# A change to a kernel

A Trainium2 kernel in raw Bass. Each change is traced through the code before it is run; then its result is given, and at the end why.

## The inputs

From the reference program:

~~~python
D_MODEL = 1024
BATCH = 1
SEQ = 512
DEPTH = 2
GRID_W = 64
CTX_LEN = 256
ATTN_HEADS = 4
ATTN_HEAD_DIM = 64
ATTN_V_DIM = 2 * ATTN_HEAD_DIM
ATTN_WIDTH = ATTN_HEADS * ATTN_V_DIM
QK_WIDTH = ATTN_HEADS * 2 * ATTN_HEAD_DIM
POOL_WINDOWS = (2, 4, 8, 16)
POOL_WIDTH = D_MODEL // 4
POOL_GROUP = POOL_WIDTH // len(POOL_WINDOWS)
CONV_WIDTH = D_MODEL // 4
CONV_KERNEL = 31
CONV_PAD = CONV_KERNEL // 2
MIX_WIDTH = ATTN_WIDTH + POOL_WIDTH + CONV_WIDTH
IN_WIDTH = 2 * QK_WIDTH + ATTN_WIDTH + POOL_WIDTH + 2 * CONV_WIDTH
SPLITS = (QK_WIDTH, 2 * QK_WIDTH, 2 * QK_WIDTH + ATTN_WIDTH,
          2 * QK_WIDTH + ATTN_WIDTH + POOL_WIDTH,
          2 * QK_WIDTH + ATTN_WIDTH + POOL_WIDTH + CONV_WIDTH)
FFN_HIDDEN = ((8 * D_MODEL + 3 * 256 - 1) // (3 * 256)) * 256
ROPE_THETA = 10000.0
EPS = 1e-6
BLOCK_Q = 128
DEPTH_2 = 1
V_HEAD_DIM = 128
QK_NOPE_DIM = 128
QK_ROPE_DIM = 64
Q_LORA_RANK = 256
KV_LORA_RANK = 256
MLA_HEADS = D_MODEL // (2 * V_HEAD_DIM)
def setup_inputs(seed=0):
    out = dict(first_inputs(seed))
    for name, value in second_inputs(seed + 1).items():
        if name != "x":
            out[name + "_2"] = value
    return out
def setup_inputs(seed=0):
    import zlib
    import numpy as np
    out = dict(_drawn_inputs(seed))
    spreads = {}
    factors = {'b_mod': 3.061,
     'norm1_g': 8.0,
     'q_norm_g': 8.0,
     'k_norm_g': 8.0,
     'lambda_q1': 6.71,
     'lambda_k1': 8.0,
     'lambda_q2': 27.064,
     'lambda_k2': 2.846,
     'subln_g': 46.277,
     'pool_scale': 8.0,
     'conv_dw_b': 64.0,
     'conv_ln_g': 64.0,
     'conv_ln_b': 64.0,
     'norm2_g': 6.446,
     'ctx_2': 6.376,
     'c_ctx_2': 2.701,
     'b_mod_2': 2.929,
     'g_norm_mix_2': 4.187,
     'g_norm_ffn_2': 16.298,
     'g_q_norm_2': 24.841,
     'w_uq_2': 3.503,
     'g_kv_norm_2': 24.499,
     'lb_fwd_2': 8.0,
     'lb_bwd_2': 8.0,
     'g_hgrn_norm_2': 44.445}
    for name, (base, spread) in spreads.items():
        noise = np.random.default_rng([zlib.crc32(name.encode()), seed]).standard_normal(out[name].shape)
        drawn = base * np.exp(spread * noise) if base else spread * noise
        out[name] = __import__('jax').numpy.asarray(drawn.astype(out[name].dtype))
    for name, factor in factors.items():
        out[name] = (out[name] * factor).astype(out[name].dtype)
    return out
~~~

## The kernel

This version passes the check below. Parts that the changes do not touch are left out, as marked.

~~~python
import math
from contextlib import ExitStack
import numpy as np
import concourse.bass as bass
from concourse import mybir
F32 = mybir.dt.float32
F32R = mybir.dt.float32r
I32 = mybir.dt.int32
ALU = mybir.AluOpType
ACT = mybir.ActivationFunctionType
AXX = mybir.AxisListType.X
P = 128
D = 1024
KD = D // P
LAT, CTX = 512, 256
TOK = LAT + CTX
GRID_W = 64
EPS = 1e-6
THETA = 10000.0
HEADS = 4
DH = 64
# ... lines 22 to 26 left out
POOL_LAT, POOL_CTX = WPAD, 3 * WPAD + LAT
CONV_W = PAD + LAT + PAD + CTX + PAD
CONV_LAT, CONV_CTX = PAD, 2 * PAD + LAT
# ... lines 30 to 32 left out
CHUNK = 64
NCH = TOK // CHUNK
NCH_LAT = LAT // CHUNK
LAMBDA_INIT = [0.8 - 0.6 * math.exp(-0.3 * l) for l in range(2)]
# ... lines 37 to 40 left out
C_ID, C_ONE, C_BLK, C_SWA, C_SWB, C_MF, C_MB, C_INVI, C_INVE, C_EPS, C_N = (
    0, 128, 256, 384, 512, 640, 768, 896, 898, 930, 932)
def constants():
# ... lines 44 to 50 left out
    same = i[:, None] // CHUNK == i[None] // CHUNK
    c[:, C_MF:C_MF + P] = same & (i[:, None] <= i[None])
    c[:, C_MB:C_MB + P] = same & (i[:, None] >= i[None])
    for t in range(2):
        for half in range(2):
            w = WINDOWS[2 * t + half]
            rows = slice(64 * half, 64 * half + 64)
# ... lines 58 to 64 left out
    row, col = (tok // GRID_W).astype(np.float32), (tok % GRID_W).astype(np.float32)
# ... lines 66 to 78 left out
def program(nc, a, out, layers=3):
    n_in = (10, 10, 14)
    base_in, base_out, base_ffn = [], [], []
    n = 0
    for l in range(3):
        base_in.append(n)
# ... lines 85 to 87 left out
    blocks_used = n if layers == 3 else base_in[layers]
    tok_all = (TOK, LAT, LAT)
    parts = [[(0, LAT), (LAT, CTX)] if t == TOK else [(0, LAT)] for t in tok_all]
    units = []
# ... lines 92 to 105 stand in the diff
    def place(pairs, blocks):
        for m, n in zip(pairs, blocks):
            pair_in_block[n] = m
            pair_order.append(m)
    place([(0, 4), (0, 5), (0, 6)], [base_in[0] + b for b in (1, 4, 7)])
# ... lines 111 to 148 left out
        return sum(w for _, w in in_pieces(l, b))
    ctx = ExitStack()
    with ctx:
        def sb(name, shape, dt=F32, scope=ctx):
            return scope.enter_context(nc.sbuf_tensor(name, shape, dt))
        def sem(name):
            return ctx.enter_context(nc.semaphore(name))
# ... lines 156 to 161 left out
        lam = sb("lam", [P, 2])
        lam_exp = sb("lam_exp", [P, 4])
# ... lines 164 to 166 left out
        gscale = sb("gscale", [P, KD, 2])
        mod_bias = sb("mod_bias", [P, 2, 256])
        mod_ctx = sb("mod_ctx", [P, 2, 256])
# ... lines 170 to 183 stand in the diff
            k_gate = sb("k_gate", [P, 2, HEADS, TOK], F32, s)
        with ExitStack() as s:
            k_nope = sb("k_nope", [P, HEADS, TOK], F32, s)
            q_nope = sb("q_nope", [P, HEADS, LAT], F32, s)
            q_rope = sb("q_rope", [P, 2, LAT], F32, s)
# ... lines 189 to 194 stand in the diff
            probs_t = sb("probs_t", [P, TOK // P, LAT], F32, s)
        with ExitStack() as s:
            g_buf = sb("g_buf", [P, 6144], F32, s)
        with ExitStack() as s:
# ... lines 199 to 201 left out
        with ExitStack() as s:
            y_out = sb("y_out", [P, LAT // P, D], F32, s)
        h_lo = sb("h_lo", [P, KD, TOK], F32R)
        with ExitStack() as s:
# ... lines 206 to 212 left out
        with ExitStack() as s:
            sq = sb("sq", [P, 2, TOK], F32, s)
            n_wide = sb("n_wide", [P, TOK // P, P], F32, s)
# ... lines 216 to 221 stand in the diff
            u_pool = sb("u_pool", [P, 2, POOL_W], F32, s)
            u_conv = sb("u_conv", [P, 2, CONV_W], F32, s)
            with ExitStack() as s2:
                conv_acc = sb("conv_acc", [P, 2, CONV_W - 2 * PAD], F32, s2)
        with ExitStack() as s:
# ... lines 227 to 262 left out
        ps = ctx.enter_context(nc.psum_tensor("ps", [P, 4096], F32))
        ident = const[:, C_ID:C_ID + P]
        ones = const[:, C_ONE:C_ONE + P]
        eps = const[:, C_EPS:C_EPS + 1]
# ... lines 267 to 277 left out
        psum_free = [sem("psum_free0"), sem("psum_free1")]
# ... lines 279 to 281 left out
        p_sq, p_ss, p_std, p_inv, p_spread, p_turned, p_swap, p_rot, p_done = (
            sem("p_sq"), sem("p_ss"), sem("p_std"), sem("p_inv"), sem("p_spread"), sem("p_turned"),
# ... lines 284 to 290 stand in the diff
        m_inv, m_spread, m_turned, c_inv, c_spread, c_turned = (sem("m_inv"), sem("m_spread"), sem("m_turned"),
                                                                sem("c_inv"), sem("c_spread"), sem("c_turned"))
# ... lines 293 to 312 left out
        def ffn_blocks(l):
            b, g0 = base_ffn[l], 0
# ... lines 315 to 348 left out
        def _(sp):
# ... lines 350 to 388 left out
            def load_swap(l, j):
                n = base_in[l] + 4 + j
                sp.wait_ge(psum_free[n % 2], n // 2 + 1)
                if l or j >= 2:
                    sp.wait_ge(p_rot, 4 * l + j - 1 if j >= 2 else 4 * l)
# ... lines 394 to 396 left out
            def load_in(l, b):
# ... lines 398 to 402 left out
                to = raw[:, s, 0:KD * w].rearrange("p (k n) -> p k n", n=w)
                pieces = in_pieces(l, b)
                at = 0
                for first, width in pieces:
                    src = w_in[l][:, first:first + width].rearrange("(k p) n -> p k n", p=P)
                    if len(pieces) == 2:
                        sp.dma_start(to[:, :, at:at + width], src).then_inc(w_landed[s], 16)
                    else:
                        sp.dma_start(to[:, 0:4, :], src[:, 0:4, :]).then_inc(w_landed[s], 16)
                        sp.dma_start(to[:, 4:8, :], src[:, 4:8, :]).then_inc(w_landed[s], 16)
                    at += width
            def load_cols(n, s, weights, cols, k):
                sp.wait_ge(lo_ready, n - 1)
                to = raw[:, s, 0:k * 256].rearrange("p (k n) -> p k n", n=256)
                src = weights[:, cols].rearrange("(k p) n -> p k n", p=P)
                sp.dma_start(to[:, 0:k // 2, :], src[:, 0:k // 2, :]).then_inc(w_landed[s], 16)
                sp.dma_start(to[:, k // 2:k, :], src[:, k // 2:k, :]).then_inc(w_landed[s], 16)
# ... lines 420 to 429 left out
            for l in range(layers):
# ... lines 431 to 436 left out
                for b in range(4):
# ... lines 438 to 448 left out
                    if l == 1 and layers == 3 and b == 1:
                        sp.wait_ge(gemm_done, base_in[1] + 10)
# ... lines 451 to 464 left out
                for b_up, b_down, g0, g in ffn_blocks(l):
                    for i in range(g):
# ... lines 467 to 469 left out
                        to = raw[:, s, :].rearrange("p (k n) -> p k n", n=256)
# ... lines 471 to 486 left out
        SUM_AT, SUM_C = 3072, 3584
        def token_columns(pe, at, square, tiles, first, last):
            for j in range(tiles):
                ins = pe.matmul(ps[:, at + j:at + j + 1], square[:, P * j:P * j + P], ones[:, 0:1],
                                start=first and j == 0, stop=last, skip_group_check=True)
            return ins
        def turn_wide(pe, at, wide, tiles):
            for j in range(tiles):
                ins = pe.transpose(ps[:, at + P * j:at + P * j + P], wide[:, P * j:P * j + P], ident)
            return ins
        def spread(engine, to, root, tiles):
            to, root = to.rearrange("p (j f) -> p j f", f=P), root.unsqueeze(2).to_broadcast([P, tiles, P])
# ... lines 499 to 505 stand in the diff
        def pv_number(l, u):
            return pv_base[l] + sum(v["last"] for v in units[l][:u])
        def score_at(l, u, c):
            return 1024 * ((comps[l] * u + c) % 3)
        def turn_steps(v):
            return [(0, 4), (4, 6)] if v["nk"] == TOK else [(0, 2)]
        def turn_number(l, u):
            return sum(len(turn_steps(v)) for k in range(l) for v in units[k]) + sum(len(turn_steps(v)) for v in units[l][:u])
        def attention_pe(pe, l, scores, values):
# ... lines 515 to 527 left out
            def turn(u, step):
                if step >= len(turn_steps(us[u])):
                    return
                if step == 0:
                    pe.wait_ge(at_a, unit_base[l] + u + 1)
                if turn_number(l, u) + step:
                    pe.wait_ge(at_copied, turn_number(l, u) + step)
                first, end = turn_steps(us[u])[step]
# ... lines 536 to 539 left out
            def times_v(u):
                if not us[u]["last"]:
                    return
                j, nk = pv_number(l, u), us[u]["nk"] // P
                pe.wait_ge(at_copied, turn_number(l, u + 1))
                if j > pv_base[l]:
                    pe.wait_ge(at_saved, j)
                gw = us[u]["gw"]
# ... lines 548 to 550 left out
                ins.then_inc(at_pv, 1)
# ... lines 552 to 565 left out
        def attention_act(act, l, output, saved=None):
            us, nc_ = units[l], comps[l]
            def exponentials(u, c):
# ... lines 569 to 573 left out
                act.activation(probs[:, u % 2, c, 0:v["nk"]], ps[:, at:at + v["nk"]], ACT.Exp,
                               bias=small[:, u % 2, c:c + 1], accum_out=small[:, u % 2, 2 + c:3 + c],
                               scale=qk_root[:, v["h"], v["q"] // P, c:c + 1] if l < 2 else 1.0).then_inc(at_exp, 1)
            def copy_turned(u, step):
# ... lines 578 to 580 left out
                if us[u]["i"] == 0 and step == 0 and pv_number(l, u) > pv_base[l]:
                    act.wait_ge(at_pv, pv_number(l, u))
# ... lines 583 to 586 left out
            def save(u):
                if us[u]["last"]:
                    act.wait_ge(at_pv, pv_number(l, u) + 1)
                    act.activation(output(us[u]), ps[:, PV_AT:PV_AT + us[u]["gw"]], ACT.Copy).then_inc(at_saved, 1)
                    if saved and (u + 1 == len(us) or us[u + 1]["h"] != us[u]["h"]):
                        act.wait_ge(at_saved, pv_number(l, u) + 1)
# ... lines 593 to 606 left out
        def attention_dve(dve, l, link, background):
            us, nc_ = units[l], comps[l]
            def combine(u):
                nk = us[u]["nk"]
                e0, sm = probs[:, u % 2, 0, 0:nk], small[:, u % 2, :]
                dve.wait_ge(at_exp, comp_base[l] + nc_ * (u + 1))
                link(dve.reciprocal(sm[:, 4:4 + nc_], sm[:, 2:2 + nc_]))
                if nc_ == 2:
                    e1 = probs[:, u % 2, 1, 0:nk]
                    link(dve.tensor_scalar(e1, e1, sm[:, 5:6], lam[:, l:l + 1], ALU.mult, ALU.mult))
                    ins = dve.scalar_tensor_tensor(e0, e0, sm[:, 4:5], e1, ALU.mult, ALU.subtract)
                else:
                    ins = dve.tensor_scalar(e0, e0, sm[:, 4:5], None, ALU.mult)
                ins.then_inc(at_a, 1)
            for u, v in enumerate(us):
                for c in range(nc_):
                    dve.wait_ge(at_s, comp_base[l] + nc_ * u + c + 1)
                    at = score_at(l, u, c)
                    top = small[:, u % 2, c:c + 1]
                    ins = dve.tensor_reduce(top, ps[:, at:at + v["nk"]], AXX, ALU.max, negate=True)
                    if l < 2:
                        link(ins)
                        ins = dve.tensor_tensor(top, top, qk_root[:, v["h"], v["q"] // P, c:c + 1], ALU.mult)
                    ins.then_inc(at_max, 1)
# ... lines 631 to 658 stand in the diff
                if turn_number(l, u):
                    pe.wait_ge(at_copied, turn_number(l, u))
                for step, (first, end) in enumerate(turn_steps(us[u])):
                    if step and pv_number(l, u):
                        pe.wait_ge(at_saved, pv_number(l, u))
                    for k in range(first, end):
                        at = TURN_AT + P * k
                        ins = pe.transpose(ps[:, at:at + P], probs[:, u % 2, 0, P * k:P * k + P], ident)
                    ins.then_inc(at_t, 1)
            def times_v(u):
                if not us[u]["last"]:
                    return
                j, nk = pv_number(l, u), us[u]["nk"] // P
# ... lines 672 to 681 stand in the diff
            for u in range(len(us)):
                if u + 2 < len(us):
                    score(u + 2)
# ... lines 685 to 688 left out
        def double_act(act, l, output, saved):
            us = units[l]
            def exponentials(u):
                v = us[u]
# ... lines 693 to 719 stand in the diff
                    exponentials(u + 1)
# ... lines 721 to 726 stand in the diff
            def top(u):
# ... lines 728 to 750 stand in the diff
            frm, acc = u_conv[:, t, k:k + width], conv_acc[:, t, 0:width]
            if k == 0:
                b = col_a[:, A_DWB + 2 * l + t:A_DWB + 2 * l + t + 1]
                ins = dve.tensor_scalar(acc, frm, w, b, ALU.mult, ALU.add)
            else:
                dve.wait_ge(c_acc[t], TAPS * l + k)
                ins = dve.scalar_tensor_tensor(acc, frm, w, acc, ALU.mult, ALU.add)
            ins.then_inc(c_acc[t], 1)
        def block_floats(n):
            for l in range(3):
                if n < base_out[l]:
                    return KD * in_width(l, n - base_in[l])
# ... lines 763 to 776 left out
        STATE = [5, 6, 7, 0, 1, 2, 3, 4, 5, 6, 7]
        def state_at(c):
            return 1024 * (c % 2) + P * (c // 2)
        def last_layer_pe(pe, products, products_nat, block_ready):
# ... lines 781 to 788 left out
            for s in range(2):
                pe.wait_ge(psum_free[s], base_out[2] // 2)
            for i, width in enumerate((LAT, TOK)):
                for t in range(2):
                    pe.wait_ge(l_sq, 2 * i + t + 1)
                    token_columns(pe, SUM_AT + 512 * i, l_square[:, t, :], width // P, t == 0, t == 1).then_inc(l_ss, 1)
# ... lines 795 to 821 left out
            for e in range(ED):
# ... lines 823 to 826 left out
                for c in ORDER[d][:-1]:
                    rows = slice(CHUNK * (c % 2), CHUNK * (c % 2) + CHUNK)
# ... lines 829 to 1139 left out
            def link(ins):
                steps[0] += 1
                ins.then_inc(pool_step, 1)
                pool.wait_ge(pool_step, steps[0])
# ... lines 1144 to 1208 left out
        def _(act):
# ... lines 1210 to 1216 left out
            def norm_square(ni, m):
                T = norm_tokens(ni)
# ... lines 1219 to 1238 left out
            def norm(ni):
                T = norm_tokens(ni)
                act.wait_ge(n_ss, ni + 1)
                act.activation(n_root[:, 0:T // P], ps[:, 0:T // P], ACT.Sqrt, bias=eps, scale=1.0 / D).then_inc(n_std, 1)
# ... lines 1243 to 1245 left out
                for m in range(KD):
                    act.wait_ge(n_xg, KD * ni + m + 1)
                    for c, (t0, tw) in enumerate(spans(T)):
                        ins = act.activation(h_hi[:, m, t0:t0 + tw], xg[:, m % 2, t0:t0 + tw], ACT.Identity,
                                             bias=modc[:, l % 2, 24 * which + m, c:c + 1])
                    ins.then_inc(n_hi, 1)
            rows = [("norm1_g", A_N1, 16), ("norm2_g", A_N2, 16), ("subln_g", A_SUB, 2), ("pool_scale", A_PS, 4),
# ... lines 1253 to 1273 left out
            act.activation(lam_exp[:, :], ps[:, 3072:3076], ACT.Exp).then_inc(lam_e, 1)
            for l in range(layers):
                T = tok_all[l]
# ... lines 1277 to 1285 left out
                else:
# ... lines 1287 to 1289 left out
                    def roots(j):
                        act.wait_ge(p_ss, 4 * l + j + 1)
                        tiles = (T if j < 2 else TOK) // P
                        at = (3072, 3584)[j % 2] + 24 * (j // 2)
                        act.activation(qk_root[:, 2 * j:2 * j + 2, 0:tiles, :],
                                       ps[:, at:at + 4 * tiles].rearrange("p (t j c) -> p t j c", t=2, c=2), ACT.Sqrt,
                                       bias=const[:, C_EPS + 1:C_EPS + 2] if j < 2 else eps,
                                       scale=1.0 if j < 2 else 1.0 / DH).then_inc(p_std, 1)
                    def spread_root(i):
                        act.wait_ge(p_inv, 4 * l + i // 2 + 1)
                        if i >= 6:
                            act.wait_ge(p_turned, 4 * l + i - 5)
# ... lines 1302 to 1304 left out
                    for b in range(10):
# ... lines 1306 to 1309 left out
                        if b < 2:
# ... lines 1311 to 1314 left out
                            for t0, tw in parts[l]:
                                frm, to = in_at(n % 2, 0, t0), CONV_CTX if t0 else CONV_LAT
                                ins = act.activation(u_conv[:, b, to:to + tw], ps[:, frm:frm + tw], ACT.Copy)
                        elif b < 4:
                            act.wait_ge(pad_ready, 2 * l + 2)
                            for t0, tw in parts[l]:
                                frm, to = in_at(n % 2, 0, t0), POOL_CTX if t0 else POOL_LAT
                                ins = act.activation(u_pool[:, b - 2, to:to + tw], ps[:, frm:frm + tw], ACT.Copy)
                        elif b < 8:
# ... lines 1324 to 1326 left out
                            elif l:
                                act.wait_ge(p_turned, 4 * l)
# ... lines 1329 to 1333 left out
                            for t0, tw in pieces:
                                ins = act.activation(qk[:, 2 * j:2 * j + 2, t0:t0 + tw], both_tiles(at, t0), ACT.Copy, scale=gain)
                        else:
                            act.wait_ge(p_ss, 4 * l + 4)
                            ins = act.activation(v_nat[:, :, 256 * (b - 8):256 * (b - 7)],
                                                 ps[:, at:at + 1536].rearrange("p (t n) -> p t n", n=256), ACT.Copy)
                        ins.then_inc(psum_free[n % 2], 1)
                        if b == 7:
                            roots(3)
                            spread_root(4)
# ... lines 1344 to 1349 stand in the diff
                    double_act(act, l, lambda u: qk[:, u["h"], u["g0"]:u["g0"] + u["gw"]], head_square)
                    if l == 0:
                        act.wait_ge(att_pair, 1)
                        pair_out(lambda to, frm: act.activation(to, frm, ACT.Copy), PAIR_ATT, ATT_MOD_AT)
                    tiles = T // P
                    for t in range(2):
# ... lines 1356 to 1364 stand in the diff
                            at = t0 + (PAD if t0 else 0)
                            ins = act.activation(c_square[:, t, t0:t0 + tw], conv_acc[:, t, at:at + tw], ACT.Square)
                        ins.then_inc(c_sq, 1)
                    act.wait_ge(m_inv, l + 1)
                    for h in range(HEADS):
                        spread(act, qk[:, 4 + h, 0:T], n_root[:, tiles * h:tiles * (h + 1)], tiles).then_inc(m_spread, 1)
                    act.wait_ge(c_ss, l + 1)
                    act.activation(n_root[:, HEADS * tiles:(HEADS + 1) * tiles], ps[:, SUM_C:SUM_C + tiles], ACT.Sqrt,
                                   bias=eps, scale=1.0 / 256).then_inc(c_std, 1)
                    for h in range(HEADS):
                        act.wait_ge(m_o, 4 * l + h + 1)
                        act.activation(h_hi[:, h, 0:T], mix_f[:, h % 2, 0:T], ACT.Copy).then_inc(m_hi, 1)
# ... lines 1377 to 1380 left out
                    for t in range(2):
                        act.wait_ge(c_yn, 2 * l + t + 1)
                        k = 2 * l + t
                        for t0, tw in parts[l]:
                            at = t0 + (PAD if t0 else 0)
                            ins = act.activation(mix_f[:, t, t0:t0 + tw], conv_acc[:, t, at:at + tw], ACT.Silu,
                                                 bias=col_a[:, A_LNB + k:A_LNB + k + 1],
                                                 scale=col_a[:, A_LNG + k:A_LNG + k + 1])
                        ins.then_inc(c_f, 1)
                        act.wait_ge(c_f, 2 * l + t + 1)
                        act.activation(h_hi[:, 6 + t, 0:T], mix_f[:, t, 0:T], ACT.Copy).then_inc(m_hi, 1)
                last_blocks(2 * l + 1, base_out[l])
                norm(2 * l + 1)
                for b_up, b_down, g0, g in ffn_blocks(l):
                    for i in range(g):
# ... lines 1396 to 1400 left out
                        act.wait_ge(psum_free[s], n // 2 + 1)
                        act.activation(hid_hi[:, i, 0:T], ffn_h[:, s, 0:T], ACT.Copy).then_inc(f_hi, 1)
# ... lines 1403 to 1409 left out
            for t in range(8):
                act.wait_ge(o_t, t + 1)
                act.activation(y_out[:, t // 2, 512 * (t % 2):512 * (t % 2) + 512],
                               ps[:, 1024 + 512 * (t % 2):1536 + 512 * (t % 2)], ACT.Copy).then_inc(o_copied, 1)
        @block.vector
        def _(dve):
            steps = [0]
            def link(ins):
                steps[0] += 1
                ins.then_inc(dve_step, 1)
                dve.wait_ge(dve_step, steps[0])
# ... lines 1421 to 1432 left out
            def norm_add(ni, m):
                T = norm_tokens(ni)
# ... lines 1435 to 1437 left out
                dve.tensor_tensor(n_acc[:, 0:T], n_acc[:, 0:T], sq[:, m % 2, 0:T], ALU.add).then_inc(n_added, 1)
# ... lines 1439 to 1442 left out
            def norm(ni, gain, mods_needed):
                T = norm_tokens(ni)
# ... lines 1445 to 1452 left out
                tiles = T // P
# ... lines 1454 to 1480 left out
            def pair_steps(m, lo, hi):
                i, both = pair_at[m], pair_both(m)
                chains, base = (2 if both else 1), pair_ops[i]
                if lo == 0:
                    dve.wait_ge(mod_landed, 48 * (i + 1))
                for step in range(lo, hi):
                    part = 1 - step % 2 if both else 0
                    tile = step // chains
                    w, to = mod_w[:, :, 256 * tile:256 * tile + 256], mod_part(slice(0, 2), part, both)
                    by = cond[:, m[0] // 2, tile, part:part + 1]
                    if step >= chains:
                        dve.wait_ge(mod_mul, base + step - chains + 1)
                    elif step:
                        dve.wait_ge(mod_mul, base + step)
# ... lines 1495 to 1505 left out
            def add_to_x(n, b, l, chunk, sp_):
# ... lines 1507 to 1514 left out
                ins.then_inc(psum_free[s], 1)
# ... lines 1516 to 1530 left out
                                  ALU.mult).then_inc(lam_mul, 1)
            for l in range(2):
# ... lines 1533 to 1540 stand in the diff
            dve.wait_ge(cond_ready, 4)
            for l in range(layers):
                T = tok_all[l]
                norm(2 * l, (A_N1, A_N1 + 8, A_GM)[l], len(mods_first) if l == 0 else pairs_saved((l, 11)))
                if l == 2:
                    last_layer_dve(dve, link)
                else:
                    def conv_input(t):
                        n = base_in[l] + t
                        dve.wait_ge(psum_free[n % 2], n // 2 + 1)
# ... lines 1551 to 1555 left out
                    def inverse(j):
                        dve.wait_ge(p_std, 4 * l + j + 1)
                        root = qk_root[:, 2 * j:2 * j + 2, 0:(T if j < 2 else TOK) // P, :]
                        dve.reciprocal(root, root).then_inc(p_inv, 1)
                    def rotate(j):
                        dve.wait_ge(p_swap[j % 2], 32 * (2 * l + j // 2 + 1))
                        other, tiles = qk_swap[:, j % 2, :, :], qk[:, 2 * j:2 * j + 2, 0:LAT]
                        dve.tensor_tensor(other, other, rot[:, 1:2, 0:LAT].to_broadcast([P, 2, LAT]), ALU.mult)
                        link(dve.tensor_tensor(tiles, tiles, rot[:, 0:1, 0:LAT].to_broadcast([P, 2, LAT]), ALU.mult))
                        dve.tensor_tensor(tiles, tiles, other, ALU.add).then_inc(p_rot, 1)
                    def finish_k(i):
                        dve.wait_ge(p_turned, 4 * l + i - 3)
                        dve.wait_ge(p_rot, 4 * l + i // 2 + 1)
                        n = base_in[l] + 4 + i // 2
                        dve.wait_ge(psum_free[n % 2], n // 2 + 1)
                        dve.tensor_tensor(qk[:, i, :], qk[:, i, :], ps[:, 3072:3072 + TOK], ALU.mult).then_inc(p_done, 1)
# ... lines 1572 to 1577 left out
                            conv_tap(dve, l, t, k)
                    for j in range(2):
                        inverse(j)
# ... lines 1581 to 1602 stand in the diff
                        dve.wait_ge(pool_ready, l + 1)
                        for t in range(2):
                            for win, rows in ((win_s, slice(0, 64)), (win_t, slice(64, 128))):
                                for t0, tw in parts[l]:
                                    at = POOL_CTX if t0 else POOL_LAT
                                    u = u_pool[rows, t, at:at + tw]
                                    ins = dve.scalar_tensor_tensor(u, win[rows, t, at:at + tw],
                                                                   const[rows, C_INVI + t:C_INVI + t + 1], u,
# ... lines 1611 to 1618 stand in the diff
                            pair_steps(PAIR_ATT, u, u + 1)
                    double_dve(dve, l, link, background)
                    tiles = T // P
                    dve.wait_ge(c_sum, l + 1)
                    for t in range(2):
                        for t0, tw in parts[l]:
# ... lines 1625 to 1632 stand in the diff
                        dve.scalar_tensor_tensor(h_lo[:, 4 + t, 0:T], ps[:, 1024 * (t + 1):1024 * (t + 1) + T],
                                                 col_a[:, A_PS + 2 * l + t:A_PS + 2 * l + t + 1],
                                                 h_hi[:, 4 + t, 0:T].bitcast(F32), ALU.mult, ALU.subtract).then_inc(m_lo, 1)
                    def head_low(h):
                        dve.wait_ge(m_hi, 8 * l + 3 + h)
                        dve.tensor_tensor(h_lo[:, h, 0:T], mix_f[:, h % 2, 0:T], h_hi[:, h, 0:T].bitcast(F32), ALU.subtract
                                          ).then_inc(m_lo, 1)
                    for h in range(HEADS):
# ... lines 1641 to 1646 left out
                        if h == 0:
                            dve.wait_ge(c_std, l + 1)
                            root = n_root[:, HEADS * tiles:(HEADS + 1) * tiles]
                            dve.reciprocal(root, root).then_inc(c_inv, 1)
# ... lines 1651 to 1659 left out
                    for t in range(2):
                        dve.wait_ge(m_hi, 8 * l + 7 + t)
                        dve.tensor_tensor(h_lo[:, 6 + t, 0:T], mix_f[:, t, 0:T], h_hi[:, 6 + t, 0:T].bitcast(F32),
                                          ALU.subtract).then_inc(m_lo, 1)
# ... lines 1664 to 1682 left out
                for b_up, b_down, g0, g in ffn_blocks(l):
                    for i in range(g):
# ... lines 1685 to 1689 left out
                        dve.tensor_tensor(ffn_h[:, s, 0:T], ffn_sg[:, s, 0:T], ps[:, 2048 * s + 1024:2048 * s + 1024 + T],
                                          ALU.mult).then_inc(psum_free[s], 1)
# ... lines 1692 to 1709 left out
        def _(pe):
# ... lines 1711 to 1730 left out
            def norm(ni, next_block):
                pe.wait_ge(psum_free[0], next_block // 2) if next_block else None
                T = norm_tokens(ni)
# ... lines 1734 to 1740 left out
            def pair_sum(m, at):
                both = pair_both(m)
                pe.wait_ge(mod_mul, pair_ops[pair_at[m] + 1])
                for ring in range(2):
                    for e in range(2):
                        for part in range(2 if both else 1):
                            to = at + (4 * ring + 2 * e + part if both else 2 * ring + e)
# ... lines 1748 to 1806 left out
            for l in range(layers):
                T = tok_all[l]
# ... lines 1809 to 1961 left out
~~~

## The check

Each version is built for the chip and then run in the instruction-level simulator with its race detector on. The run must end, and the outputs must be finite and agree with the reference within bounds. A version can fail by a data race, a semaphore race, a deadlock, NaN or inf, wrong values, a read of memory that it has not written, or a refusal by the build. The simulator fills memory that was never written with NaN and refuses most reads of bytes that still belong to an earlier tile. The race detector takes semaphore waits and drains, with what follows from them, as order. Queue order serves between TensorE's matmuls and transposes, except in the row-tile case below; on another engine it does not order a compute instruction's write after an earlier compute instruction's read, whatever the distance. It also counts as data races, when nothing orders them, two engines on one PSUM bank and 32-partition quadrant, reads included; two matmuls from different row tiles of one tiling mode into one bank and quadrant; and two Pool instructions in which different Q7 cores both read or both write the same 16 partitions, the cores being counted from each operand's start partition. A wait on an engine's compute instruction covers its earlier compute instructions. Most reads of SBUF or PSUM bytes last written under another tensor's name are refused, padding included.

## Change 1, to the kernel above

~~~diff
--- before.py
+++ after.py
@@ -92,14 +92,18 @@
     for l in range(3):
         us = []
         for h in range(HEADS):
-            us += [dict(h=h, q=q * P, i=q, last=q == 3, k0=0, nk=TOK, g0=0, gw=LAT) for q in range(4)]
+            if l == 2:
+                us += [dict(h=h, q=q * P, i=q, last=q == 3, k0=0, nk=TOK, g0=0, gw=LAT) for q in range(4)]
+                continue
+            us += [dict(h=h, q=q * P, i=q % 2, last=q % 2 == 1, k0=0, nk=TOK, g0=q // 2 * 2 * P, gw=2 * P)
+                   for q in range(4)]
             if l == 0:
                 us += [dict(h=h, q=LAT + q * P, i=q, last=q == 1, k0=LAT, nk=CTX, g0=LAT, gw=CTX) for q in range(2)]
         units.append(us)
     unit_base = [0, len(units[0]), len(units[0]) + len(units[1])]
     comps = (2, 2, 1)
     comp_base = [0, 2 * unit_base[1], 2 * unit_base[2]]
-    pv_base = [0, 8, 12]
+    pv_base = [0, 12, 20]
     mods_first = [(0, j) for j in range(8)]
     blocks_of_ffn = sum(GROUPS) + 4 * len(GROUPS)
     pair_in_block, pair_order = {}, []
@@ -170,14 +174,19 @@
         mod_row = mod_ctx[0:2, :, :]
         n_root = sb("n_root", [P, 6 * TOK // P])
         small = sb("small", [P, 2, 8])
+        sums = sb("sums", [P, HEADS * TOK // P])
+        sums_eps = sb("sums_eps", [P, HEADS * TOK // P])
         x = sb("x", [P, KD, TOK])
         raw = sb("raw", [P, 2, 2048])
         w_hi = sb("w_hi", [P, 2, 2048], F32R)
         w_lo = sb("w_lo", [P, 2, 2048], F32R)
         pool_wt = sb("pool_wt", [P, 2, P])
         mod_w = sb("mod_w", [P, 2, 2048])
-        qk_sq = sb("qk_sq", [P, 2, TOK])
-        qk_swap = sb("qk_swap", [P, 2, 2, LAT])
+        with ExitStack() as s:
+            qk_sq = sb("qk_sq", [P, 2, TOK], F32, s)
+            qk_swap = sb("qk_swap", [P, 2, 2, LAT], F32, s)
+        sq_hi = sb("sq_hi", [P, 2, TOK], F32R)
+        swap_hi = sb("swap_hi", [P, 4 * LAT], F32R)
         qk_root = sb("qk_root", [P, 2 * HEADS, TOK // P, 2])
         lb = sb("lb", [P, 2, 2, HEADS])
         with ExitStack() as s:
@@ -189,6 +198,7 @@
         with ExitStack() as s:
             win_s = sb("win_s", [P, 2, POOL_W], F32, s)
             win_t = sb("win_t", [P, 2, POOL_W], F32, s)
+            far_hi = sb("far_hi", [P, 3 * TOK + CTX], F32R, s)
         h_hi = sb("h_hi", [P, KD, TOK], F32R)
         with ExitStack() as s:
             probs = sb("probs", [P, 2, 2, TOK], F32, s)
@@ -216,6 +226,8 @@
             xg = sb("xg", [P, 2, TOK], F32, s)
             hid_hi = sb("hid_hi", [P, GROUPS[0], TOK], F32R, s)
             hid_lo = sb("hid_lo", [P, GROUPS[0], TOK], F32R, s)
+        with ExitStack() as s:
+            qk_lo = sb("qk_lo", [P, 8, TOK], F32R, s)
         with ExitStack() as s:
             qk = sb("qk", [P, 8, TOK], F32, s)
             v_nat = sb("v_nat", [P, TOK // P, 512], F32, s)
@@ -284,7 +296,8 @@
             [sem("p_swap0"), sem("p_swap1")], sem("p_rot"), sem("p_done"))
         at_s, at_max, at_exp, at_a = sem("at_s"), sem("at_max"), sem("at_exp"), sem("at_a")
         at_t, at_copied, at_pv, at_saved = sem("at_t"), sem("at_copied"), sem("at_pv"), sem("at_saved")
-        q_pad = sem("q_pad")
+        at_tail = sem("at_tail")
+        s_hi, s_lo, m_arg = sem("s_hi"), sem("s_lo"), sem("m_arg")
         pad_ready, pool_ready = sem("pad_ready"), sem("pool_ready")
         m_sq, m_ss, m_std, m_o, m_hi, m_lo = (sem("m_sq"), sem("m_ss"), sem("m_std"), sem("m_o"), sem("m_hi"),
                                               sem("m_lo"))
@@ -499,7 +512,7 @@
             if engine is nc.scalar:
                 return engine.activation(to, root, ACT.Copy)
             return engine.tensor_copy(to, root)
-        TURN_AT, PV_AT = 3072, 3584
+        TURN_AT, PV_AT, PV2_AT = 3072, 3584, 3840
         RSTD_AT = 2048
         FIRST_AT = (3584, 2560, 2048)
         n_acc = n_wide[:, :, :].rearrange("p j f -> p (j f)")
@@ -631,28 +644,61 @@
                 if background:
                     background(u)
                 combine(u)
-        swap_flat = qk_swap[:, :, :, :].rearrange("p a b c -> p (a b c)")
-        def q_other(h):
-            return swap_flat[:, TOK * h:TOK * h + TOK] if h < 2 else qk_sq[:, h - 2, :]
+        def q_hi(h, q0, q1):
+            if h == 3:
+                return swap_hi[:, 2 * TOK + q0:2 * TOK + q1] if q1 <= LAT else far_hi[:, 3 * TOK + q0 - LAT:3 * TOK + q1 - LAT]
+            return (swap_hi, sq_hi[:, 0, :], far_hi)[h][:, q0:q1]
+        def k_hi(h, k0, k1):
+            base = (swap_hi[:, TOK:2 * TOK], sq_hi[:, 1, :], far_hi[:, TOK:2 * TOK], far_hi[:, 2 * TOK:3 * TOK])[h]
+            return base[:, k0:k1]
+        def hi_parts(l, h):
+            q = [(0, LAT)] + ([(LAT, TOK)] if l == 0 else [])
+            if h < 3 and l == 0:
+                q = [(0, TOK)]
+            return [(q_hi(h, a, b), h, a, b) for a, b in q] + [(k_hi(h, 0, TOK), 4 + h, 0, TOK)]
+        def hi_number(l, h):
+            return sum(len(hi_parts(m, g)) for m in range(2) for g in range(HEADS) if (m, g) < (l, h))
+        def split_heads_hi(act, l, h):
+            act.wait_ge(p_done, 4 * l + h + 1)
+            for to, tile, a, b in hi_parts(l, h):
+                act.activation(to, qk[:, tile, a:b], ACT.Copy).then_inc(s_hi, 1)
+        def split_heads_lo(dve, l, h):
+            n = hi_number(l, h)
+            for i, (hi, tile, a, b) in enumerate(hi_parts(l, h)):
+                dve.wait_ge(s_hi, n + i + 1)
+                ins = dve.tensor_tensor(qk_lo[:, tile, a:b], qk[:, tile, a:b], hi.bitcast(F32), ALU.subtract)
+            ins.then_inc(s_lo, 1)
         def double_at(u, v, c):
-            return 1536 * (u % 2) + v["nk"] * c
+            return 1536 * (u % 2) + (TOK if v["nk"] == TOK else 512) * c
         def double_pe(pe, l, values):
             us = units[l]
             def score(u):
                 v = us[u]
-                h, nk = v["h"], v["nk"]
+                h, q0 = v["h"], v["q"]
                 if u == 0 or us[u - 1]["h"] != h:
-                    pe.wait_ge(p_done, 4 * l + h + 1)
-                    pe.wait_ge(q_pad, 2 * l + h // 2 + 1)
+                    pe.wait_ge(s_lo, 4 * l + h + 1)
                 if u >= 2:
                     pe.wait_ge(at_exp, comp_base[l] + 2 * u - 2)
-                for c, q in ((0, qk[:, h, :]), (1, q_other(h))):
-                    at, k0 = double_at(u, v, c), 0
-                    while k0 < nk:
-                        kw = min(nk - k0, 512 - (at + k0) % 512)
-                        ins = pe.matmul(ps[:, at + k0:at + k0 + kw], q[:, v["q"]:v["q"] + P],
-                                        qk[:, 4 + h, v["k0"] + k0:v["k0"] + k0 + kw], start=True, stop=True)
-                        k0 += kw
+                def product(c, j, k0, k1):
+                    rows = slice(DH * c, DH * c + DH)
+                    q = (qk_lo[:, h, q0:q0 + P] if j == 1 else q_hi(h, q0, q0 + P))[rows, :]
+                    k = (qk_lo[:, 4 + h, k0:k1] if j == 2 else k_hi(h, k0, k1))[rows, :]
+                    at = double_at(u, v, c) + k0 - v["k0"]
+                    return pe.matmul(ps[:, at:at + k1 - k0], q, k, start=(j == 0), stop=(j == 2))
+                if v["nk"] == TOK:
+                    for j in range(3):
+                        ins = product(0, j, 512, TOK)
+                    ins.then_inc(at_tail, 1)
+                    for j in range(3):
+                        product(0, j, 0, 512)
+                        product(1, j, 256, TOK)
+                    pe.wait_ge(at_tail, 16 * l + 4 * h + q0 // P + 1)
+                    for j in range(3):
+                        ins = product(1, j, 0, 256)
+                else:
+                    for j in range(3):
+                        product(0, j, LAT, TOK)
+                        ins = product(1, j, LAT, TOK)
                 ins.then_inc(at_s, 2)
             def turn(u):
                 pe.wait_ge(at_a, unit_base[l] + u + 1)
@@ -672,10 +718,9 @@
                 pe.wait_ge(at_copied, turn_number(l, u + 1))
                 if j:
                     pe.wait_ge(at_saved, j)
-                gw = us[u]["gw"]
                 for k in range(nk):
-                    ins = pe.matmul(ps[:, PV_AT:PV_AT + gw], values(us[u]["k0"] // P + k, us[u]["h"]), probs_t[:, k, 0:gw],
-                                    start=(k == 0), stop=(k == nk - 1))
+                    ins = pe.matmul(ps[:, PV2_AT:PV2_AT + 256], values(us[u]["k0"] // P + k, us[u]["h"]),
+                                    probs_t[:, k, 256 * (j % 2):256 * (j % 2) + 256], start=(k == 0), stop=(k == nk - 1))
                 ins.then_inc(at_pv, 1)
             score(0)
             score(1)
@@ -693,27 +738,31 @@
                 act.wait_ge(at_max, comp_base[l] + 2 * u + 2)
                 if u >= 2:
                     act.wait_ge(at_t, turn_number(l, u - 1))
-                for c in range(2):
+                col = tok_all[l] // P * v["h"] + v["q"] // P
+                for c, total in ((0, sums[:, col:col + 1]), (1, small[:, u % 2, 3:4])):
                     at = double_at(u, v, c)
                     act.activation(probs[:, u % 2, c, 0:v["nk"]], ps[:, at:at + v["nk"]], ACT.Exp,
-                                   bias=small[:, u % 2, c:c + 1], accum_out=small[:, u % 2, 2 + c:3 + c],
+                                   bias=small[:, u % 2, c:c + 1], accum_out=total,
                                    scale=qk_root[:, v["h"], v["q"] // P, c:c + 1]).then_inc(at_exp, 1)
             def copy_turned(u):
-                if us[u]["i"] == 0 and pv_number(l, u):
-                    act.wait_ge(at_pv, pv_number(l, u))
-                i = us[u]["i"]
+                j, i = pv_number(l, u), us[u]["i"]
+                if i == 0 and j >= 2:
+                    act.wait_ge(at_pv, j - 1)
+                to = 256 * (j % 2) + P * i
                 for step, (first, end) in enumerate(turn_steps(us[u])):
                     act.wait_ge(at_t, turn_number(l, u) + step + 1)
-                    act.activation(probs_t[:, first:end, P * i:P * i + P],
+                    act.activation(probs_t[:, first:end, to:to + P],
                                    ps[:, TURN_AT + P * first:TURN_AT + P * end].rearrange("p (k q) -> p k q", q=P), ACT.Copy
                                    ).then_inc(at_copied, 1)
             def save(u):
                 if us[u]["last"]:
                     act.wait_ge(at_pv, pv_number(l, u) + 1)
-                    act.activation(output(us[u]), ps[:, PV_AT:PV_AT + us[u]["gw"]], ACT.Copy).then_inc(at_saved, 1)
+                    act.activation(output(us[u]), ps[:, PV2_AT:PV2_AT + 256], ACT.Copy).then_inc(at_saved, 1)
                     if u + 1 == len(us) or us[u + 1]["h"] != us[u]["h"]:
                         act.wait_ge(at_saved, pv_number(l, u) + 1)
                         saved(us[u]["h"])
+            act.wait_ge(p_turned, 4 * l + 4)
+            split_heads_hi(act, l, 1)
             exponentials(0)
             for u in range(len(us)):
                 if u + 1 < len(us):
@@ -721,6 +770,8 @@
                 if u:
                     save(u - 1)
                 copy_turned(u)
+                if u in (1, 3):
+                    split_heads_hi(act, l, 2 + u // 2)
             save(len(us) - 1)
         def double_dve(dve, l, link, background):
             us = units[l]
@@ -728,23 +779,27 @@
                 v = us[u]
                 dve.wait_ge(at_s, comp_base[l] + 2 * u + 2)
                 at, tops = double_at(u, v, 0), small[:, u % 2, 0:2]
-                link(dve.tensor_reduce(tops, ps[:, at:at + 2 * v["nk"]].rearrange("p (c k) -> p c k", c=2), AXX, ALU.max,
-                                       negate=True))
+                apart = double_at(u, v, 1) - at
+                link(dve.tensor_reduce(tops, ps[:, at:at + 2 * apart].rearrange("p (c k) -> p c k", c=2)[:, :, 0:v["nk"]],
+                                       AXX, ALU.max, negate=True))
                 dve.tensor_tensor(tops, tops, qk_root[:, v["h"], v["q"] // P, :], ALU.mult).then_inc(at_max, 2)
             def combine(u):
-                nk = us[u]["nk"]
+                nk, v = us[u]["nk"], us[u]
                 e0, e1, sm = probs[:, u % 2, 0, 0:nk], probs[:, u % 2, 1, 0:nk], small[:, u % 2, :]
+                col = tok_all[l] // P * v["h"] + v["q"] // P
                 dve.wait_ge(at_exp, comp_base[l] + 2 * u + 2)
-                link(dve.reciprocal(sm[:, 4:6], sm[:, 2:4]))
-                link(dve.tensor_scalar(e1, e1, sm[:, 5:6], lam[:, l:l + 1], ALU.mult, ALU.mult))
-                dve.scalar_tensor_tensor(e0, e0, sm[:, 4:5], e1, ALU.mult, ALU.subtract).then_inc(at_a, 1)
+                link(dve.reciprocal(sm[:, 4:5], sm[:, 3:4]))
+                link(dve.tensor_scalar(sm[:, 5:6], sums[:, col:col + 1], sm[:, 4:5], lam[:, l:l + 1], ALU.mult, ALU.mult))
+                dve.scalar_tensor_tensor(e0, e1, sm[:, 5:6], e0, ALU.mult, ALU.add).then_inc(at_a, 1)
             top(0)
             top(1)
             for u in range(len(us)):
                 combine(u)
-                background(u)
                 if u + 2 < len(us):
                     top(u + 2)
+                background(u)
+            link(dve.scalar_tensor_tensor(sums_eps[:, 0:tok_all[l] // P * HEADS], sums[:, 0:tok_all[l] // P * HEADS], P * EPS,
+                                          sums[:, 0:tok_all[l] // P * HEADS], ALU.mult, ALU.mult))
         def conv_tap(dve, l, t, k):
             width = CONV_W - 2 * PAD if l == 0 else LAT
             w = col_b[:, 62 * l + 2 * k + t:62 * l + 2 * k + t + 1]
@@ -1344,6 +1399,8 @@
                             spread_root(5)
                         if b == 8:
                             spread_root(6)
+                            act.wait_ge(p_rot, 4 * l + 4)
+                            split_heads_hi(act, l, 0)
                             spread_root(7)
                     def head_square(h):
                         act.activation(qk[:, 4 + h, 0:T], qk[:, h, 0:T], ACT.Square).then_inc(m_sq, 1)
@@ -1356,9 +1413,9 @@
                         act.wait_ge(pw_ps, 2 * l + t + 1)
                         act.activation(h_hi[:, 4 + t, 0:T], ps[:, 1024 * (t + 1):1024 * (t + 1) + T], ACT.Copy,
                                        scale=col_a[:, A_PS + 2 * l + t:A_PS + 2 * l + t + 1]).then_inc(m_hi, 1)
-                    act.wait_ge(m_ss, l + 1)
-                    act.activation(n_root[:, 0:HEADS * tiles], ps[:, SUM_AT:SUM_AT + HEADS * tiles], ACT.Sqrt, bias=eps,
-                                   scale=1.0 / P).then_inc(m_std, 1)
+                    act.wait_ge(m_arg, l + 1)
+                    act.activation(n_root[:, 0:HEADS * tiles], n_root[:, 0:HEADS * tiles], ACT.Sqrt, scale=1.0 / P
+                                   ).then_inc(m_std, 1)
                     for t in range(2):
                         act.wait_ge(c_yc, 2 * l + t + 1)
                         for t0, tw in parts[l]:
@@ -1533,8 +1590,8 @@
                 dve.tensor_scalar(gsub[:, l:l + 1], col_a[:, A_SUB + l:A_SUB + l + 1], 1.0 - LAMBDA_INIT[l], None, ALU.mult)
             dve.wait_ge(lam_e, 1)
             for l in range(2):
-                link(dve.scalar_tensor_tensor(lam[:, l:l + 1], lam_exp[:, l:l + 1], LAMBDA_INIT[l],
-                                              lam_exp[:, 2 + l:3 + l], ALU.add, ALU.subtract))
+                link(dve.scalar_tensor_tensor(lam[:, l:l + 1], lam_exp[:, 2 + l:3 + l], LAMBDA_INIT[l],
+                                              lam_exp[:, l:l + 1], ALU.subtract, ALU.subtract))
             for m in range(1, KD):
                 norm_add(0, m)
             first_mods()
@@ -1581,22 +1638,13 @@
                         rotate(j)
                     if l == 0:
                         pair_all((0, 6))
-                    def pad(j):
-                        for b in range(2 * j, 2 * j + 2):
-                            dve.tensor_copy(q_other(b)[DH:P, 0:T], qk[DH:P, b, 0:T])
-                            ins = dve.memset(q_other(b)[0:DH, 0:T], 0.0)
-                        link(ins)
-                        dve.memset(qk[DH:P, 2 * j:2 * j + 2, 0:T], 0.0).then_inc(q_pad, 1)
                     for j in range(2, 4):
                         inverse(j)
                         rotate(j)
-                    dve.wait_ge(p_rot, 4 * l + 4)
-                    for j in range(2):
-                        n = base_in[l] + 4 + j
-                        dve.wait_ge(psum_free[n % 2], n // 2 + 1)
-                    pad(0)
                     for i in range(4, 8):
                         finish_k(i)
+                        if i == 4:
+                            split_heads_lo(dve, l, 0)
                     for s in range(2):
                         dve.wait_ge(psum_free[s], base_out[l] // 2)
                     def window_means():
@@ -1611,8 +1659,8 @@
                                                                    ALU.mult, ALU.subtract)
                         ins.then_inc(pooled, 1)
                     def background(u):
-                        if u == 1:
-                            pad(1)
+                        if u in (0, 2, 4):
+                            split_heads_lo(dve, l, 1 + u // 2)
                         if u == len(units[l]) // 2:
                             window_means()
                         if l == 0 and u < 2 * KD:
@@ -1625,8 +1673,11 @@
                             y = conv_acc[:, t, t0 + (PAD if t0 else 0):t0 + (PAD if t0 else 0) + tw]
                             ins = dve.scalar_tensor_tensor(y, ps[:, t0:t0 + tw], -1.0 / 256, y, ALU.mult, ALU.add)
                         ins.then_inc(c_yc, 1)
+                    root = n_root[:, 0:HEADS * tiles]
+                    dve.wait_ge(m_ss, l + 1)
+                    dve.tensor_tensor(root, sums_eps[:, 0:HEADS * tiles], ps[:, SUM_AT:SUM_AT + HEADS * tiles], ALU.add
+                                      ).then_inc(m_arg, 1)
                     dve.wait_ge(m_std, l + 1)
-                    root = n_root[:, 0:HEADS * tiles]
                     dve.reciprocal(root, root).then_inc(m_inv, 1)
                     for t in range(2):
                         dve.wait_ge(m_hi, 8 * l + 1 + t)
~~~

### Trace

1. Hunks in order.
- `units`: layers 0 and 1 group latent queries in pairs (`gw=2*P`); `pv_base = [0, 12, 20]`.
- SBUF: new `sums`, `sums_eps`; `qk_sq` and `qk_swap` scoped, followed by `sq_hi`, `swap_hi` (F32R).
- `far_hi` (F32R) in the scope of `win_s`, `win_t`.
- `qk_lo` (F32R) in its own scope before `qk`'s.
- Semaphores: `q_pad` out; `at_tail`, `s_hi`, `s_lo`, `m_arg` in.
- `PV2_AT = 3840`.
- `q_hi`, `k_hi`, split helpers, `double_at`, and `score` as 64-row products, three per group.
- `times_v` writes `ps[:, 3840:4096]` from one half of `probs_t`.
- ScalarE: `accum_out` into `sums`, `copy_turned` halves, `save`, hi splits.
- VectorE: strided `top`, new `combine`, `background` moved after `top`, `sums_eps`.
- ScalarE `split_heads_hi(act, l, 0)` at `b == 8`.
- Sqrt reads `n_root` behind `m_arg`.
- `lam` changes sign.
- `pad` and its waits removed; `split_heads_lo(dve, l, 0)` after `finish_k(4)`.
- `background` runs lo splits at u = 0, 2, 4.
- `root = sums_eps + ps[SUM_AT]`, incrementing `m_arg`.

2. Counts. Layer 0 has 6 units per head, with `last` at q=1, q=3 and the second context unit: 3 × 4 = 12. Layer 1 has 2 × 4 = 8, so 20. `pv_base` agrees. `at_tail` rises once per latent unit, 16 per layer; the wait `16*l + 4*h + q0//P + 1` gives 1 for (0,0,0), 16 for (0,3,3), 17 for (1,0,0). Each equals the unit's own increment. `hi_parts` has 2, 2, 2, 3 parts in layer 0 and 2 each in layer 1; ScalarE emits heads in order 0, 1, 2, 3, so `hi_number` matches `s_hi`.

3. Aliasing. A closed scope gives its bytes to the next allocation. `sq_hi` (1536 floats) lies on `qk_sq`, `swap_hi` (2048) on `qk_swap`. `qk_lo` (6144 floats) and `qk` start at the same address only if both scopes open on the same base. As printed, `qk_lo`'s `with ExitStack() as s:` closes before the next `with ExitStack() as s:` that allocates `qk`. The hunk shows `hid_lo` in a scope that ends just above, then the two sibling scopes at the same indentation. The kernel depends on this reuse elsewhere (`k_gate`, `k_nope`, `win_s`, then `h_hi`). So `qk_lo[:, t, :]` has the bytes of `qk[:, t, :]`, with the same shape `[P, 8, TOK]`.

4. The in-place split. `dve.tensor_tensor(qk_lo[:, tile, a:b], qk[:, tile, a:b], hi.bitcast(F32), ALU.subtract)` overwrites the tile under the name `qk_lo`. Does anything read it later as `qk`? Head 0: tiles 0 and 4. `finish_k(4)` precedes, and `wait_ge(s_hi, ...)` follows ScalarE's copy, which waited `p_done`. Later `finish_k(5..7)` touch other tiles. `score` now reads only `qk_lo` and the hi buffers. `save` rewrites `qk[:, h, g0:g0+256]` after `at_pv`, which follows the scores of that pair's queries; later pairs use other columns of `qk_lo[:, h]`. `head_square` reads `qk[:, h, 0:T]` after every group of the head was saved. No read crosses names here.

5. Hi buffers against their old tenants. Head 0 writes `swap_hi[0:1536]` after `act.wait_ge(p_rot, 4*l+4)`, the last `rotate`, which is the last printed reader of `qk_swap`. Head 1 writes `sq_hi` after `p_turned >= 4*l+4`. Head 3's q takes `swap_hi[1536:2048]`. `far_hi` is 2560 floats at offset `4*POOL_W` of its scope, which `h_hi` (6144 floats) follows on the same base. Heads 2 and 3 write it at u = 1 and 3, after the input products that read `h_hi`; `double_dve` starts behind `psum_free >= base_out[l] // 2`. The `h_hi` rewrites come after `double_act`. `POOL_W` is left out, so the exact overlap cannot be formed. In layer 1, `load_swap` waits on `p_rot` and the `psum_free` of a layer-1 block, long after layer 0's scores.

6. Deadlock. `score(u+2)` for head 1 needs `s_lo` 2, given in `background(0)`, which needs `split_heads_hi(1)`, issued before `exponentials(0)`. Layer 1, head 2 starts at u=8: lo at `background(2)`, hi after `copy_turned(1)`. Head 3: `background(4)`, hi after `copy_turned(3)`. In `double_dve`, `top(u+2)` precedes `background(u)`: `top(4)` in layer 1 needs `s_lo` of head 1, already given at u=0. `background(2)` follows `top(4)`, which needs `score(4)` and `at_exp` of unit 2, not blocked by it. No cycle forms.

7. Row tiles within one latent unit. Rows 0:64 (c=0) and 64:128 (c=1) are different row tiles. The Trainium skill, "PSUM — Partial Sum Buffer", says different row tiles must not use one bank at once and software must order them. Even u: c0 occupies 0..768, c1 768..1536. The c0 tail writes 512..768 (bank 1), c0 0..512 (bank 0), c1 keys 256..768 go to 1024..1536 (bank 2), c1 keys 0..256 to 768..1024 (bank 1), behind `pe.wait_ge(at_tail, ...)`. Its `start` clears bits in bank 1 only after the tail group ended. Odd u: the same at banks 3, 4, 5. Context units: c0 at 0..256 or 1536..1792, c1 at 512..768 or 2048..2304, separate banks. Across units of one parity, `at_exp` orders all. This closes.

8. Context `top`. `apart` is 512; the view spans 1024 columns but `[:, :, 0:256]` reads only written columns.

9. Bank 7. `TURN_AT = 3072`: step 0 writes k=0..3 at 3072..3584 (bank 6), step 1 k=4, 5 at 3584..3840 (bank 7). `times_v` now writes 3840..4096, also bank 7, while ScalarE reads bank 7 in the step-1 copy and in `save`. `times_v(u)` waits `at_copied >= turn_number(l, u+1)`, covering copies up to unit u, and `at_saved >= j`. The danger is the step-1 copy of unit u+1 overlapping `times_v(u)`. `turn` step 1 of u+1 waits `at_saved >= pv_number(l, u+1)` = j+1, so it follows `save(u)`, which follows `at_pv`. That requires `times_v(u)` to be issued before it; the loop order is in lines 685 to 688, left out. ScalarE issues `save(u-1)` before `copy_turned(u)`, consistent with it. For a unit with i=1, step 1 waits `at_saved >= j`, the previous group's save, and `at_copied` covers the previous copy. Context turns use bank 6 only. Closed by those waits.

10. `probs_t` halves. Group j writes half j%2 after `at_pv >= j-1`, meaning group j-2 finished. Context groups use k=0, 1 only, both written.

11. `sums` and `small`. `col` spans 6h+0..5 in layer 0 and 4h+0..3 in layer 1, all written. `combine(u)` reads after `at_exp`. `exponentials(u+2)` rewrites `small[..., 3]` after `at_max`, now issued after `combine(u)` on VectorE, so it is covered. `sm[:, 4:6]` is rewritten by `combine(u+2)` after `link`s. The final `sums_eps` op is linked before its reader.

12. Arithmetic. New `lam` = e2 − init − e1 = −λ. The new rows are e0 − λ·(s0/s1)·e1 = s0 × the old rows. The norm becomes sqrt((ss + 128·EPS·s0²)/128) = s0 × the old root, so the ratio is unchanged. s0 lies between 1 and 768, no overflow. `attention_dve` with `nc_ == 2` is not reached for layers 0 and 1. The score keeps hi·hi + lo·hi + hi·lo.

13. `n_root[0:4*tiles]` is now written by VectorE with one PSUM input, after `m_ss`; earlier readers belong to the norm and, in layer 1, also to layer 0's `spread`, long before. ScalarE's read of `SUM_C` (bank 7) differs from bank 6. The removed `psum_free` waits for q blocks are implied by `p_rot` through `p_swap`, and the hi copies follow those evacuations on ScalarE's queue behind `p_rot`.

14. Weighing. No fault follows from the printed lines. SBUF growth is small thanks to aliasing. The riskiest new access is the pair of row tiles in bank 1 or 4, closed by `pe.wait_ge(at_tail, ...)`; next is bank 7, closed by `at_saved`. The forecast is a pass.

Verdict before the run: it passes the check (chance of passing: 62 in 100).

### Result

The version passed the check. It also gave the right result on a Trainium2 chip.

## Why change 1 passed

A near version failed with a data race:

~~~text
PsumBankConflict: PSUM bank conflict (core 0): PE WRITE(ps) and the earlier PE WRITE(ps) both use PSUM bank 1, partitions 0-31, and nothing orders them: the earlier instruction is PE instruction #1211 and engine PE is only synchronized with PE instructions through #1202. PSUM collision: two Tensor Engine matmuls from different row tiles (stationary operands at SBUF partitions 0 and 64, tiling mode 64x128) write the same PSUM bank quadrant (partitions 0-127 and 0-127) without ordering. The PE array runs different row tiles of one tiling mode concurrently; on trn2 this is NRT error 1004 (PSUM_COLLISION) at 4 or more fp32 columns per matmul and silently wrong sums at 1-2 columns.
[cut]
~~~

From that version to this one:

~~~diff
--- before.py
+++ after.py
@@ -297,4 +297,5 @@
         at_s, at_max, at_exp, at_a = sem("at_s"), sem("at_max"), sem("at_exp"), sem("at_a")
         at_t, at_copied, at_pv, at_saved = sem("at_t"), sem("at_copied"), sem("at_pv"), sem("at_saved")
+        at_tail = sem("at_tail")
         s_hi, s_lo, m_arg = sem("s_hi"), sem("s_lo"), sem("m_arg")
         pad_ready, pool_ready = sem("pad_ready"), sem("pool_ready")
@@ -687,8 +688,10 @@
                 if v["nk"] == TOK:
                     for j in range(3):
-                        product(0, j, 512, TOK)
+                        ins = product(0, j, 512, TOK)
+                    ins.then_inc(at_tail, 1)
                     for j in range(3):
                         product(0, j, 0, 512)
                         product(1, j, 256, TOK)
+                    pe.wait_ge(at_tail, 16 * l + 4 * h + q0 // P + 1)
                     for j in range(3):
                         ins = product(1, j, 0, 256)
~~~

The change splits each score into two 64-row products: `rows = slice(DH * c, DH * c + DH)` puts c=0 at SBUF partition 0 and c=1 at partition 64, two row tiles. For a latent unit with even u, c=0 fills columns 0..768 and c=1 fills 768..1536. Bank 1 (512..1024) therefore takes `product(0, j, 512, TOK)` at 512..768 and `product(1, j, 0, 256)` at 768..1024. Odd u repeats this in bank 4.

The deciding rule stands in the message and in the Trainium skill, "PSUM — Partial Sum Buffer", which agree: different row tiles of one tiling mode may not write one bank and quadrant unordered, and software must synchronise them. Queue order does not serve between two such writes.

The near version issued both groups with only the interleaved bank 0 and bank 2 products between them. Its message names bank 1, stationary operands at partitions 0 and 64, tiling mode 64x128; the pair is these two groups in an even unit, the earlier write being #1211, since the lines that differ do nothing but put the second group behind the first. This version adds `ins.then_inc(at_tail, 1)` on the last c=0 tail matmul and `pe.wait_ge(at_tail, 16 * l + 4 * h + q0 // P + 1)` before the c=1 group, a count equal to the unit's own increment. The chip run, separately, gave the right result.

The trace in hindsight. Step 7 decided it: it placed both row tiles in bank 1 or 4 and closed the pair with `pe.wait_ge(at_tail, ...)`, the line the near version lacked.

Step 5 is right that `h_hi` follows on the same base: it is allocated as soon as the scope of `win_s`, `win_t` and `far_hi` closes, and the scope of `probs` opens only after it. No step of the trace is shown false by the printed lines.

Step 9 rested on the left-out TensorE loop order, step 5 on the left-out value of `POOL_W`, and step 13 on the left-out end of `load_swap`. The pass settles bank 7 and the overlap of `far_hi` for the simulator's check.

To carry over. When a change splits a matmul into row tiles of one tiling mode at different start partitions, map each tile's output columns to 512-column PSUM banks, and for every bank and quadrant both tiles write, find a wait or an explicit drain on TensorE that puts the second group behind the first group's last matmul.
